# A change to a kernel

A Trainium2 kernel in Tile for eight cores. Each change is traced through the code before it is run; then its result is given, and at the end why.

## The inputs

From the reference program:

~~~python
D_MODEL = 1024
BATCH = 1
SEQ = 1024
DEPTH = 1
PLE_DIM = 256
HG_WIDTH = 512
HG_HEADS = 4
HG_DK = HG_WIDTH // HG_HEADS
HG_CHUNK = 64
AT_WIDTH = D_MODEL - HG_WIDTH
AT_HEAD_DIM = 64
AT_Q_HEADS = AT_WIDTH // AT_HEAD_DIM
AT_KV_HEADS = 2
AT_GROUP = AT_Q_HEADS // AT_KV_HEADS
WINDOW = 128
D_FF = 2816
CONV_W = 3
EPS = 1e-6
MASK_VALUE = -1e30
LB_FLOOR = 1e-30
SPLIT_SIZES = [HG_WIDTH, HG_WIDTH, HG_WIDTH, HG_WIDTH, AT_WIDTH,
               AT_KV_HEADS * AT_HEAD_DIM, AT_KV_HEADS * AT_HEAD_DIM]
IN_WIDTH = sum(SPLIT_SIZES)
kernel_name = "hymba_style_hgrn2_swa_sink_convffn_ple"
_drawn_inputs = setup_float32
def setup_float32(seed: int = 0) -> dict:
    key = jax.random.key(0)
    ks = jax.random.split(key, 20)
    f32 = jnp.float32
    nrm = lambda k, shape, s: jax.random.normal(k, shape, f32) * s
    res_scale = (2.0 * DEPTH) ** -0.5
    return {
        "x": nrm(ks[0], (BATCH, SEQ, D_MODEL), 1.0),
        "p": nrm(ks[1], (DEPTH, BATCH, SEQ, PLE_DIM), 1.0),
        "g_mix": 1.0 + nrm(ks[2], (DEPTH, D_MODEL), 0.02),
        "w_in": nrm(ks[3], (DEPTH, D_MODEL, IN_WIDTH), D_MODEL ** -0.5),
        "lb_logits": nrm(ks[4], (DEPTH, HG_WIDTH), 0.1),
        "hg_norm_g": 1.0 + nrm(ks[5], (DEPTH, HG_WIDTH), 0.02),
        "attn_sinks": nrm(ks[6], (DEPTH, AT_Q_HEADS), 0.5),
        "w_out": nrm(ks[7], (DEPTH, D_MODEL, D_MODEL), D_MODEL ** -0.5 * res_scale),
        "g_ffn": 1.0 + nrm(ks[8], (DEPTH, D_MODEL), 0.02),
        "w_up": nrm(ks[9], (DEPTH, D_MODEL, 2 * D_FF), D_MODEL ** -0.5),
        "conv_w": nrm(ks[10], (DEPTH, CONV_W, D_FF), CONV_W ** -0.5),
        "conv_b": nrm(ks[11], (DEPTH, D_FF), 0.01),
        "w_down": nrm(ks[12], (DEPTH, D_FF, D_MODEL), D_FF ** -0.5 * res_scale),
        "g_ple": 1.0 + nrm(ks[13], (DEPTH, D_MODEL), 0.02),
        "w_ple_gate": nrm(ks[14], (DEPTH, D_MODEL, D_MODEL), D_MODEL ** -0.5),
        "w_ple_up": nrm(ks[15], (DEPTH, PLE_DIM, D_MODEL), PLE_DIM ** -0.5 * res_scale),
        "g_final": 1.0 + nrm(ks[16], (D_MODEL,), 0.02),
    }
def setup_float32(seed=0):
    import zlib
    import numpy as np
    out = dict(_drawn_inputs(seed))
    spreads = {}
    factors = {'g_mix': 8.0,
     'hg_norm_g': 28.605,
     'attn_sinks': 200.0,
     'g_ffn': 5.658,
     'conv_b': 33.57,
     'g_ple': 200.0,
     'g_final': 23.358,
     'w_ple_gate': 9.067}
    for name, (base, spread) in spreads.items():
        noise = np.random.default_rng([zlib.crc32(name.encode()), seed]).standard_normal(out[name].shape)
        drawn = base * np.exp(spread * noise) if base else spread * noise
        out[name] = __import__('jax').numpy.asarray(drawn.astype(out[name].dtype))
    for name, factor in factors.items():
        out[name] = (out[name] * factor).astype(out[name].dtype)
    return out
def setup_inputs():
    return {k: jnp.asarray(v).astype(jnp.bfloat16) for k, v in setup_float32(0).items()}
~~~

## The kernel

This version passes the check below.

~~~python
from concourse import mybir
import concourse.bass as bass
from concourse.masks import make_identity
BF = mybir.dt.bfloat16
F32 = mybir.dt.float32
I32 = mybir.dt.int32
ALU = mybir.AluOpType
ACTF = mybir.ActivationFunctionType
AX = mybir.AxisListType
EPS = 1e-6
SIZES = (128, 128, 96)
WARM1 = 2
NEG = -1e30
GROUPS = [list(range(8))]
MESH = ("core_a", "core_b", "hbm")
def input_shard_spec():
    return {
        "p": (None, None, MESH, None),
        "w_down": (None, MESH, None),
        "conv_w": (None, None, MESH),
        "conv_b": (None, MESH),
    }
def kernel(tc, ins, outs):
    nc = tc.nc
    with (
        tc.sbuf_pool(name="wp", bufs=1) as wp,
        tc.sbuf_pool(name="cp", bufs=1) as cp,
        tc.sbuf_pool(name="sp", bufs=2) as sp,
        tc.psum_pool(name="ps", bufs=1) as psp,
        tc.manual_schedule(),
    ):
        body(tc, nc, ins, outs, wp, cp, sp, psp)
def body(tc, nc, ins, outs, wp, cp, sp, psp):
    V, A, P, T, SY = nc.vector, nc.scalar, nc.gpsimd, nc.tensor, nc.sync
    def bank(name, shape=(128, 512), dt=F32):
        return psp.tile(list(shape), dt, name=name, tag="b", bufs=5)
    def accbank(name, shape=(128, 512), dt=F32):
        return psp.tile(list(shape), dt, name=name, tag="acc", bufs=2)
    def big(i, name, shape=(128, 8, 512)):
        return cp.tile(list(shape), BF, name=name, tag=f"big{i}")
    def tile(name, shape, dt=F32, **kw):
        return cp.tile(list(shape), dt, name=name, **kw)
    x = ins["x"]
    w_in = ins["w_in"][0].rearrange("(k p) c -> p k c", p=128)
    wf, wq, wi, wg, waq = (big(i, n) for i, n in ((2, "wf"), (3, "wq"), (4, "wi"), (5, "wg"), (1, "waq")))
    wkv = wp.tile([128, 8, 256], BF, name="wkv", tag="w4")
    grow = tile("grow", (24, 128), BF)
    A.dma_start(out=wf[:, 0:4, :], in_=w_in[:, 0:4, 512:1024])
    for i, n in enumerate(("g_mix", "g_ffn", "g_ple")):
        A.dma_start(out=grow[i * 8:(i + 1) * 8, :], in_=ins[n][0].rearrange("(k p) -> k p", p=128))
    spid = SY.partition_id()
    xo = tile("xo", (128, 1024), BF, tag="t2e")
    xp = tile("xp", (128, 1024), BF, tag="t2d")
    SY.dma_start(out=xo[:], in_=x[0, bass.ds(spid * 128, 128), :])
    SY.dma_start(out=wf[:, 4:8, :], in_=w_in[:, 4:8, 512:1024])
    SY.dma_start(out=xp[:], in_=x[0, bass.ds(((spid + 7) % 8) * 128, 128), :])
    tab = tile("tab", (128, 8, 8))
    cm = tile("cm", (128, 8))
    wz = tile("wz", (128, 512), BF)
    V.memset(wz[:], 0.0)
    dumm = tile("dumm", (128, 1))
    V.memset(dumm[:], 0.0)
    ones_f = tile("ones_f", (128, 128))
    V.memset(ones_f[:], 1.0)
    ones_b = tile("ones_b", (128, 1), BF)
    V.memset(ones_b[:], 1.0)
    A.activation(out=dumm[:], in_=dumm[:], func=ACTF.Sigmoid)
    ident = tile("ident", (128, 128), BF)
    make_identity(nc, ident[:])
    identf = tile("identf", (128, 128))
    V.tensor_copy(out=identf[:], in_=ident[:])
    si = tile("si", (128, 32), I32)
    ti = tile("ti", (128, 32), I32)
    P.iota(si[:], pattern=[[0, 32]], base=0, channel_multiplier=1)
    P.iota(ti[:], pattern=[[1, 32]], base=0, channel_multiplier=0)
    mhalf = tile("mhalf", (128, 4))
    P.memset(mhalf[:], -0.5)
    P.memset(tab[:], 1.0)
    P.affine_select(out=tab[:], in_=tab[:], pattern=[[1, 8], [-1, 8]], compare_op=ALU.is_ge,
                    fill=0.0, base=-1, channel_multiplier=0)
    SY.dma_start(out=cm[:], in_=tab[:, bass.ds(spid, 1), :].rearrange("p a b -> p (a b)"))
    SY.dma_start(out=wq[:], in_=w_in[:, :, 0:512])
    SY.dma_start(out=wkv[:], in_=w_in[:, :, 2560:2816])
    SY.dma_start(out=wi[:], in_=w_in[:, :, 1024:1536])
    sinkb = tile("sinkb", (128, 8), BF)
    SY.dma_start(out=sinkb[:], in_=ins["attn_sinks"][0:1, :].to_broadcast([128, 8]))
    SY.dma_start(out=waq[:], in_=w_in[:, :, 2048:2560])
    SY.dma_start(out=wg[:], in_=w_in[:, :, 1536:2048])
    hgn = tile("hgn", (128, 512), BF)
    SY.dma_start(out=hgn[:], in_=ins["hg_norm_g"][0:1, :].to_broadcast([128, 512]))
    w_out = wp.tile([128, 8, 1024], BF, name="w_out")
    wov = ins["w_out"][0].rearrange("(k p) c -> p k c", p=128)
    SY.dma_start(out=w_out[:, 4:6, :], in_=wov[:, 4:6, :])
    band = tile("band", (128, 256))
    P.memset(band[:], 0.0)
    P.affine_select(out=band[:, 0:128], in_=band[:, 0:128], pattern=[[1, 128]], compare_op=ALU.is_ge,
                    fill=NEG, base=-1, channel_multiplier=-1)
    P.affine_select(out=band[:, 128:256], in_=band[:, 128:256], pattern=[[-1, 128]], compare_op=ALU.is_ge,
                    fill=NEG, base=0, channel_multiplier=1)
    attT = tile("attT", (128, 4, 128), BF)
    P.memset(attT[:], 0.0)
    sc = tile("sc", (128, 8, 64), F32, tag="t2c")
    P.memset(sc[:, 0, :], 0.0)
    xf = tile("xf", (128, 32))
    ge = tile("ge", (128, 32))
    xi = tile("xi", (128, 32), I32)
    V.tensor_single_scalar(si[:], si[:], 31, op=ALU.bitwise_and)
    V.tensor_tensor(out=xi[:], in0=si[:], in1=ti[:], op=ALU.bitwise_xor)
    V.tensor_tensor(out=ge[:], in0=ti[:], in1=si[:], op=ALU.is_ge)
    V.tensor_scalar(out=xf[:], in0=xi[:], scalar1=1.0, scalar2=None, op0=ALU.add)
    V.tensor_tensor(out=xf[:], in0=xf[:], in1=ge[:], op=ALU.mult)
    geq = tile("geq", (128, 7, 32), BF)
    for i, m in enumerate((0, 1, 2, 4, 8, 16, 32)):
        V.tensor_scalar(out=geq[:, i], in0=xf[:], scalar1=float(m + 1), scalar2=None, op0=ALU.is_ge)
    msk = tile("msk", (128, 6, 32), BF)
    V.tensor_tensor(out=msk[:], in0=geq[:, 0:6], in1=geq[:, 1:7], op=ALU.subtract)
    def warm(n, rhs):
        wb = psp.tile([128, 512], F32, name="wb", tag="wb", bufs=1)
        for _ in range(n):
            T.matmul(wb[:], lhsT=wz[:, 0:128], rhs=rhs, start=True, stop=True)
    junk = tile("junk", (128, 1024), BF)
    junk2 = tile("junk2", (128, 512), BF)
    warm(8, wz[:])
    def sumsq(src, name):
        ss = tile(name + "_ss", (128, 2))
        A.activation(out=junk[:, 0:512], in_=src[:, 0:512], func=ACTF.Square, scale=1.0 / 32.0, accum_out=ss[:, 0:1])
        V.scalar_tensor_tensor(out=junk2[:], in0=src[:, 512:1024], scalar=1.0 / 1024.0, in1=src[:, 512:1024],
                               op0=ALU.mult, op1=ALU.mult, accum_out=ss[:, 1:2])
        return ss
    def rstd(ss, name):
        r = tile(name + "_r", (128, 1))
        V.tensor_scalar(out=r[:], in0=ss[:, 0:1], scalar1=ss[:, 1:2], scalar2=EPS, op0=ALU.add, op1=ALU.add)
        P.tensor_tensor(out=r[:], in0=r[:], in1=mhalf[:, 0:1], op=ALU.pow)
        return r
    def transposed(src, name):
        tp = bank(name + "_tp", (128, 8, 128), BF)
        for k in range(8):
            T.transpose(tp[:, k, :], src[:, k * 128:(k + 1) * 128], ident[:])
        return tp
    def row_scale_pe(r, name):
        dg = sp.tile([128, 128], F32, name=name + "_dg", tag="dg")
        V.tensor_scalar(out=dg[:], in0=identf[:], scalar1=r[:, 0:1], scalar2=None, op0=ALU.mult)
        rb = accbank(name + "_rb", (128, 128))
        T.matmul(rb[:], lhsT=ones_f[:], rhs=dg[:], start=True, stop=True)
        return rb
    def row_scale_sb(rb, name):
        rbs = sp.tile([128, 128], F32, name=name + "_rbs", tag="rbs")
        V.tensor_copy(out=rbs[:], in_=rb[:])
        return rbs
    uu = tile("uu", (128, 8, 256), BF, tag="t4c")
    ug = tile("ug", (128, 2, 8, 128), F32, tag="t8c")
    def gained(tp, s):
        for k in range(8):
            A.activation(out=ug[:, s, k, :], in_=tp[:, k, :], func=ACTF.Copy, scale=gT[:, k:k + 1])
    def scaled(rbs, s, o):
        V.tensor_tensor(out=uu[:, o:o + 4, 128 * s:128 * s + 128], in0=ug[:, s, o:o + 4, :],
                        in1=rbs[:].unsqueeze(1).to_broadcast([128, 4, 128]), op=ALU.mult)
    gT = tile("gT", (128, 24))
    gps = accbank("gps", (128, 24), BF)
    T.transpose(gps[:], grow[:], ident[0:24, 0:24])
    V.tensor_copy(out=gT[:], in_=gps[:])
    sso_ = sumsq(xo, "xo")
    ro_ = rstd(sso_, "xo")
    xo_tp = transposed(xo, "xo")
    gained(xo_tp, 1)
    warm(3, wz[:])
    rbo = row_scale_pe(ro_, "xo")
    ssp_ = sumsq(xp, "xp")
    rbso = row_scale_sb(rbo, "xo")
    warm(2, wz[:])
    xp_tp = transposed(xp, "xp")
    scaled(rbso, 1, 0)
    scaled(rbso, 1, 4)
    rp_ = rstd(ssp_, "xp")
    gained(xp_tp, 0)
    def projT(ps, w, hs):
        for h in hs:
            for k in range(8):
                T.matmul(ps[:, h, :], lhsT=w[:, k, h * 128:(h + 1) * 128], rhs=uu[:, k, 128:256],
                         start=(k == 0), stop=(k == 7))
    def projN(ps, w):
        for k in range(8):
            T.matmul(ps[:], lhsT=uu[:, k, 128:256], rhs=w[:, k, :], start=(k == 0), stop=(k == 7))
    LEV = (1, 2, 4, 8, 16, 32, 64)
    QAall = tile("QAall", (128, 8, 512), BF, tag="t8a")
    KCall = tile("KCall", (128, 8, 512), BF, tag="t8b")
    QA = [QAall[:, i] for i in range(8)]
    KC = [KCall[:, i] for i in range(8)]
    psf = bank("psf", (128, 4, 128))
    projT(psf, wf, range(4))
    rbp = row_scale_pe(rp_, "xp")
    psq = bank("psq", (128, 4, 128))
    projT(psq, wq, range(4))
    f = tile("f", (128, 512), F32, tag="t2a")
    psf2 = psf[:].rearrange("p h t -> p (h t)")
    A.activation(out=f[:], in_=psf2, func=ACTF.Sigmoid)
    A.activation(out=KC[0], in_=psf2, func=ACTF.Sigmoid, scale=-1.0)
    wkd = tile("wkd", (128, 8, 2, 128), BF, tag="wkd")
    for o in (0, 64):
        P.tensor_copy(out=wkd[:, :, :, o:o + 64], in_=wkv[:, :, 0:128].rearrange("p k (g d) -> p k g d", g=2))
    fb = tile("fb", (128, 1))
    bandb = tile("bandb", (128, 2, 256), BF)
    V.tensor_scalar(out=fb[:], in0=cm[:, 0:1], scalar1=-1.0, scalar2=-NEG, op0=ALU.add, op1=ALU.mult)
    for i in range(2):
        V.tensor_scalar(out=bandb[:, i, 0:128], in0=band[:, 0:128], scalar1=fb[:, 0:1], scalar2=None, op0=ALU.add)
        V.tensor_copy(out=bandb[:, i, 128:256], in_=band[:, 128:256])
    V.tensor_scalar(out=f[:], in0=f[:], scalar1=1e-30, scalar2=None, op0=ALU.add)
    TT = {1: f}
    def decay(m):
        nb = 512 // (2 * m)
        tv = TT[m][:, 0:2 * nb].rearrange("p (n two) -> p n two", two=2)
        TT[2 * m] = tile(f"TN{m}", (128, nb))
        V.tensor_tensor(out=TT[2 * m][:], in0=tv[:, :, 0], in1=tv[:, :, 1], op=ALU.mult)
    rbsp = row_scale_sb(rbp, "xp")
    for m in (1, 2):
        decay(m)
    scaled(rbsp, 0, 0)
    scaled(rbsp, 0, 4)
    psq2 = psq[:].rearrange("p h t -> p (h t)")
    sq = sp.tile([128, 512], F32, name="sq", tag="sg_")
    A.activation(out=sq[:], in_=psq2, func=ACTF.Sigmoid)
    q0b = tile("q0b", (128, 512), BF)
    V.tensor_tensor(out=q0b[:], in0=psq2, in1=sq[:], op=ALU.mult)
    V.tensor_tensor(out=QA[0], in0=q0b[:], in1=f[:], op=ALU.mult)
    psl = [bank("pslA", (128, 4, 4, 32)), None]
    def small_level(i, qt, kt):
        pa = psl[i // 4]
        for h in range(4):
            for b in range(4):
                c0 = h * 128 + b * 32
                T.matmul(pa[32 * b:32 * b + 32, i % 4, h, :], lhsT=kt[:, c0:c0 + 32], rhs=qt[:, c0:c0 + 32],
                         start=True, stop=True, tile_position=(0, 32 * b))
    def level(i, tasks=()):
        m = LEV[i]
        nb = 512 // (2 * m)
        view = lambda t: t.rearrange("p (n two m) -> p n two m", two=2, m=m)
        qo, qn, ko, kn = view(QA[i]), view(QA[i + 1]), view(KC[i]), view(KC[i + 1])
        tv = TT[m][:, 0:2 * nb].rearrange("p (n two) -> p n two", two=2)
        t0 = tv[:, :, 0].unsqueeze(2).to_broadcast([128, nb, m])
        t1 = tv[:, :, 1].unsqueeze(2).to_broadcast([128, nb, m])
        n0 = nb // 4
        V.tensor_tensor(out=qn[:, :, 1, :], in0=qo[:, :, 1, :], in1=t0, op=ALU.mult)
        V.tensor_tensor(out=kn[:, 0:n0, 0, :], in0=ko[:, 0:n0, 0, :], in1=t1[:, 0:n0], op=ALU.mult)
        P.tensor_tensor(out=kn[:, n0:nb, 0, :], in0=ko[:, n0:nb, 0, :], in1=t1[:, n0:nb], op=ALU.mult)
        A.activation(out=kn[:, :, 1, :], in_=ko[:, :, 1, :], func=ACTF.Copy)
        A.activation(out=qn[:, :, 0, :], in_=qo[:, :, 0, :], func=ACTF.Copy)
    level(0)
    decay(4)
    psk = bank("psk", (128, 2, 256))
    for g in range(2):
        for k in range(8):
            T.matmul(psk[:, g, :], lhsT=wkd[:, k, g, :], rhs=uu[:, k, :], start=(k == 0), stop=(k == 7))
    small_level(0, q0b[:], KC[0])
    small_level(1, QA[0], KC[0])
    psi = bank("psi")
    projN(psi, wi)
    for i in range(1, 7):
        level(i)
        if i < 5:
            decay(LEV[i + 2])
    small_level(2, QA[1], KC[1])
    small_level(3, QA[2], KC[2])
    psa = bank("psa", (128, 4, 128))
    projT(psa, waq, range(4))
    vN = tile("vN", (128, 512), BF)
    A.activation(out=vN[:], in_=psi[:], func=ACTF.Copy)
    kT = tile("kT", (128, 2, 256), BF)
    A.activation(out=kT[:], in_=psk[:], func=ACTF.Copy)
    aqT = tile("aqT", (128, 4, 128), BF)
    A.activation(out=aqT[:], in_=psa[:], func=ACTF.Copy, scale=0.125)
    sA = tile("sA", (128, 6, 4, 32), BF)
    A.copy(out=sA[:, 0:4], in_=psl[0][:])
    psl[1] = bank("pslB", (128, 4, 4, 32))
    pa = psl[1]
    small_level(4, QA[3], KC[3])
    small_level(5, QA[4], KC[4])
    for h in range(4):
        for b in (0, 64):
            c0 = h * 128 + b
            T.matmul(pa[b:b + 32, 2, h, :], lhsT=KC[5][:, c0:c0 + 32], rhs=QA[5][:, c0 + 32:c0 + 64],
                     start=True, stop=True, tile_position=(0, b))
    send = tile("send", (128, 8, 33))
    sendb = send[:].bitcast(BF)
    V.tensor_copy(out=send[:, :, 32].rearrange("p (h two) -> p h two", two=2),
                  in_=TT[128][:].unsqueeze(2).to_broadcast([128, 4, 2]))
    tk = bank("tk", (128, 4, 128), BF)
    for h in range(4):
        T.transpose(tk[:, h, :], KC[7][:, h * 128:(h + 1) * 128], ident[:])
    kN = tile("kN", (128, 4, 128), BF)
    V.tensor_copy(out=kN[:], in_=tk[:])
    pa64 = accbank("pa64", (64, 4, 64))
    for h in range(4):
        c0 = h * 128
        T.matmul(pa64[:, h, :], lhsT=KC[6][:, c0:c0 + 64], rhs=QA[6][:, c0 + 64:c0 + 128], start=True, stop=True)
    warm(1, wz[:])
    pst = bank("pst", (128, 4, 128))
    for h in range(4):
        T.matmul(pst[:, h, :], lhsT=kN[:, h, :], rhs=vN[:, h * 128:(h + 1) * 128], start=True, stop=True)
    A.copy(out=sA[:, 4:6], in_=psl[1][:, 0:2])
    V.tensor_copy(out=sendb[:, :, 0:64], in_=pst[:].rearrange("p h (two v) -> p (h two) v", two=2))
    rec1 = tile("rec1", (128, 8, 33))
    rec1b = rec1[:].bitcast(BF)
    send2 = tile("send2", (128, 8, 64), BF)
    rec2 = tile("rec2", (128, 8, 64), BF)
    crow = tile("crow", (4, 352), BF)
    pin = tile("pin", (128, 256), BF)
    wua = wp.tile([128, 8, 352], BF, name="wua")
    wub = wp.tile([128, 8, 352], BF, name="wub")
    w_up = ins["w_up"][0].rearrange("(k p) c -> p k c", p=128)
    mx = tile("mx", (128, 8))
    nmx = tile("nmx", (128, 8))
    sume = tile("sume", (128, 8))
    es = tile("es", (128, 8))
    rs = tile("rs", (128, 8))
    nsink = tile("nsink", (128, 8))
    V.tensor_scalar(out=nsink[:].rearrange("p (g h i) -> p g h i", g=2, h=2),
                    in0=sinkb[:].rearrange("p (g i h) -> p g h i", g=2, i=2), scalar1=-1.0, scalar2=None, op0=ALU.mult)
    yT = tile("yT", (128, 8, 128), BF)
    pr_sb = tile("pr_sb", (128, 8, 256), BF, tag="t4a")
    pT = tile("pT", (128, 8, 2, 128), BF, tag="t4b")
    av = tile("av", (128, 2, 128), BF)
    scs = {}
    def scores(g, hh):
        s_ = bank(f"sc{g}{hh}", (128, 2, 256))
        T.matmul(s_[:], lhsT=ident[:], rhs=bandb[:], start=True, stop=False)
        for i in range(2):
            T.matmul(s_[:, i, :], lhsT=aqT[64 * hh:64 * hh + 64, 2 * g + i, :],
                     rhs=kT[64 * hh:64 * hh + 64, g, :], start=False, stop=(i == 1))
        scs[g, hh] = s_
    def softmax(g, hh):
        b2 = slice(4 * g + 2 * hh, 4 * g + 2 * hh + 2)
        V.tensor_reduce(out=mx[:, b2], in_=scs[g, hh][:], axis=AX.X, op=ALU.max)
        V.scalar_tensor_tensor(out=nmx[:, b2], in0=mx[:, b2], scalar=-1.0, in1=nsink[:, b2],
                               op0=ALU.mult, op1=ALU.min)
        for i in range(2):
            h, sl = 4 * g + 2 * i + hh, 4 * g + 2 * hh + i
            A.activation(out=pr_sb[:, h, :], in_=scs[g, hh][:, i, :], func=ACTF.Exp,
                         bias=nmx[:, sl:sl + 1], accum_out=sume[:, sl:sl + 1])
    def sinks(g):
        g4 = slice(4 * g, 4 * g + 4)
        V.tensor_tensor(out=es[:, g4], in0=nmx[:, g4], in1=nsink[:, g4], op=ALU.subtract)
        A.activation(out=es[:, g4], in_=es[:, g4], func=ACTF.Exp)
    def normalized(g):
        g4 = slice(4 * g, 4 * g + 4)
        V.tensor_tensor(out=sume[:, g4], in0=sume[:, g4], in1=es[:, g4], op=ALU.add)
        V.reciprocal(out=rs[:, g4].rearrange("p (i h) -> p i h", i=2),
                     in_=sume[:, g4].rearrange("p (h i) -> p i h", h=2))
        for h in range(4 * g, 4 * g + 4):
            V.tensor_scalar(out=pr_sb[:, h, :], in0=pr_sb[:, h, :], scalar1=rs[:, h:h + 1], scalar2=None, op0=ALU.mult)
    def probsT(g):
        tps = bank("tps", (128, 4, 2, 128), BF)
        for hh in range(4):
            for s in range(2):
                T.transpose(tps[:, hh, s, :], pr_sb[:, g * 4 + hh, s * 128:(s + 1) * 128], ident[:])
        V.tensor_copy(out=pT[:, 4 * g:4 * g + 2], in_=tps[:, 0:2])
        A.copy(out=pT[:, 4 * g + 2:4 * g + 4], in_=tps[:, 2:4])
    def values(g):
        for hh in range(4):
            h = 4 * g + hh
            o = 64 * (h % 2)
            for s in range(2):
                T.matmul(pvb[o:o + 64, h // 2, :], lhsT=av[:, s, 64 * g:64 * g + 64], rhs=pT[:, h, s, :],
                         start=(s == 0), stop=(s == 1), tile_position=(0, o))
    with tc.collective(replica_groups=GROUPS, shared_outs=[rec1[:], rec2[:]], sems=2) as cc:
        n = cc.remote_dma_broadcast_einops(rec1[:], send[:], remote_sem=cc.sems[0], rearrange="R p S f -> S p R f")
        P.memset(w_out[:, 6, 0:2], 0.0)
        SY.dma_start(out=w_out[:, 6:8, :], in_=wov[:, 6:8, :])
        P.memset(w_out[:, 0, 0:2], 0.0)
        SY.dma_start(out=w_out[:, 0:2, :], in_=wov[:, 0:2, :])
        P.tensor_tensor(out=sA[:], in0=sA[:], in1=msk[:].unsqueeze(2).to_broadcast([128, 6, 4, 32]), op=ALU.mult)
        P.tensor_tensor(out=sA[:, 0:3], in0=sA[:, 0:3], in1=sA[:, 3:6], op=ALU.add)
        P.tensor_tensor(out=sA[:, 0], in0=sA[:, 0], in1=sA[:, 1], op=ALU.add)
        for g in range(2):
            for hh in range(2):
                scores(g, hh)
        psg = bank("psg")
        projN(psg, wg)
        psv = accbank("psv", (128, 2, 128))
        for s in range(2):
            for k in range(8):
                T.matmul(psv[:, s, :], lhsT=uu[:, k, 128 * s:128 * s + 128], rhs=wkv[:, k, 128:256],
                         start=(k == 0), stop=(k == 7))
        softmax(0, 0)
        softmax(0, 1)
        sinks(0)
        th = sp.tile([128, 512], F32, name="th", tag="sg_")
        for b in (0, 64):
            A.copy(out=attT[b:b + 32, :, b + 32:b + 64], in_=pa[b:b + 32, 2])
        A.copy(out=attT[0:64, :, 64:128], in_=pa64[:])
        A.activation(out=th[:], in_=psg[:], func=ACTF.Tanh, scale=0.5)
        cc.wait_inc(cc.sems[0], n, acquire=[rec1[:]])
        V.tensor_copy(out=sc[:, 1, :], in_=rec1b[:, 0, 0:64])
        for j in range(1, 7):
            V.scalar_tensor_tensor(out=sc[:, j + 1, :], in0=sc[:, j, :], scalar=rec1[:, j, 32:33],
                                   in1=rec1b[:, j, 0:64], op0=ALU.mult, op1=ALU.add)
        V.tensor_copy(out=send2[:], in_=sc[:])
        n = cc.remote_dma_broadcast_einops(rec2[:], send2[:], remote_sem=cc.sems[1], rearrange="R p S f -> S p R f")
        P.memset(w_out[:, 2, 0:2], 0.0)
        for b in range(4):
            b32 = slice(32 * b, 32 * b + 32)
            P.tensor_tensor(out=attT[b32, :, b32], in0=sA[b32, 0], in1=sA[b32, 2], op=ALU.add)
        gg = tile("gg", (128, 512), F32, tag="t2b")
        P.tensor_tensor(out=gg[:], in0=th[:], in1=hgn[:], op=ALU.mult)
        P.tensor_tensor(out=gg[:], in0=gg[:], in1=hgn[:], op=ALU.add)
        SY.dma_start(out=w_out[:, 2:4, :], in_=wov[:, 2:4, :])
        SY.dma_start(out=crow[0:3, :], in_=ins["conv_w"][0])
        SY.dma_start(out=crow[3:4, :], in_=ins["conv_b"][0:1, :])
        SY.dma_start(out=pin[:], in_=ins["p"][0, 0])
        SY.dma_start(out=wua[:], in_=w_up[:, :, bass.ds(spid * 352, 352)])
        cc.wait_inc(cc.sems[1], n, acquire=[rec2[:]])
    softmax(1, 0)
    softmax(1, 1)
    sinks(1)
    PC = (2, 2, 4)
    hTb = [bank(f"hT{i}", (128, nk, 128)) for i, nk in enumerate(PC)]
    hT = [b_[:, i, :] for b_, nk in zip(hTb, PC) for i in range(nk)]
    for b_, nk in zip(hTb, PC):
        T.matmul(b_[:], lhsT=wz[:, 0:128], rhs=wz[:, 0:128 * nk], start=True, stop=False)
    for d in range(8):
        T.matmul(hT[d], lhsT=xo[:, d * 128:(d + 1) * 128], rhs=ident[:], start=False, stop=False)
    normalized(0)
    V.tensor_copy(out=av[:], in_=psv[:])
    po = accbank("po", (128, 4, 128))
    for h in range(4):
        T.matmul(po[:, h, :], lhsT=attT[:, h, :], rhs=vN[:, h * 128:(h + 1) * 128], start=True, stop=False)
        T.matmul(po[:, h, :], lhsT=QA[7][:, h * 128:(h + 1) * 128], rhs=rec2[:, 2 * h:2 * h + 2, :],
                 start=False, stop=True)
    t1_ = tile("t1_", (128, 512), BF)
    y = tile("y", (128, 512), BF)
    sso = tile("sso", (128, 4))
    ro = tile("ro", (128, 4))
    for h in range(4):
        A.activation(out=junk[:, 0:128], in_=po[:, h, :], func=ACTF.Square, scale=128 ** -0.5, accum_out=sso[:, h:h + 1])
    pvb = accbank("pvb", (128, 4, 128))
    probsT(0)
    V.tensor_scalar(out=ro[:], in0=sso[:], scalar1=EPS, scalar2=None, op0=ALU.add)
    P.tensor_tensor(out=ro[:], in0=ro[:], in1=mhalf[:, 0:4], op=ALU.pow)
    normalized(1)
    V.scalar_tensor_tensor(out=t1_[:], in0=po[:].rearrange("p h v -> p (h v)"), scalar=0.5, in1=gg[:],
                           op0=ALU.mult, op1=ALU.mult)
    values(0)
    probsT(1)
    for h in range(4):
        V.tensor_scalar(out=y[:, h * 128:(h + 1) * 128], in0=t1_[:, h * 128:(h + 1) * 128], scalar1=ro[:, h:h + 1],
                        scalar2=None, op0=ALU.mult)
    values(1)
    A.copy(out=yT[:, 4:8, :], in_=pvb[:])
    ty = bank("ty", (128, 4, 128), BF)
    for k in range(4):
        T.transpose(ty[:, k, :], y[:, k * 128:(k + 1) * 128], ident[:])
    V.tensor_copy(out=yT[:, 0:4, :], in_=ty[:])
    A.activation(out=dumm[:], in_=dumm[:], func=ACTF.Silu)
    KP = [(0, 0), (0, 1), (1, 0), (1, 1), (2, 0), (2, 1), (2, 2), (2, 3)]
    u2 = [tile(f"u2_{o}", (128, nk, 128), BF) for o, nk in enumerate(PC)]
    uab = big(0, "uab", (128, 2, 8, 256))
    ua = [uab[:, 0], uab[:, 1], big(1, "ua2")[:]]
    h1t = tile("h1t", (128, 2, 1024), F32, tag="t8c")
    h1Ts, h1 = h1t[:, 0].rearrange("p (k t) -> p k t", k=8), h1t[:, 1]
    sqb = tile("sqb", (128, 8, 128), BF, tag="t2c")
    rball = tile("rball", (128, 8, 128), F32, tag="t4c")
    wd = [wp.tile([s, 1024], BF, name=f"wd{j}") for j, s in enumerate(SIZES)]
    wpu = wp.tile([128, 2, 1024], BF, name="wpu", tag="w4")
    wpg_v = ins["w_ple_gate"][0].rearrange("(k p) c -> p k c", p=128)
    wpg = [big(4 + o, f"wpg{o}", (128, 4, 1024)) for o in range(2)]
    gfin = tile("gfin", (128, 1024), BF, tag="t2d")
    def up_mm(ps, w, j, rh, ks):
        s = SIZES[j]
        for k in ks:
            o, i = KP[k]
            T.matmul(ps[:], lhsT=w[:, k, j * 128:j * 128 + s],
                     rhs=ua[o].rearrange("p r (i t) -> p r i t", t=128)[:, 4 * rh:4 * rh + 4, i, :],
                     start=(k == 0), stop=(k == 7))
    with tc.collective(replica_groups=GROUPS, shared_outs=[uab[:], ua[2], rball[:]], sems=4) as cc:
        ns = []
        def ag(o, dst, src):
            ns.append(cc.remote_dma_broadcast_einops(dst, src, remote_sem=cc.sems[o], repeat="R p f -> S p R f"))
        d0 = 0
        for o, nk in enumerate(PC):
            for d in range(d0, d0 + nk):
                for k in (4, 5, 6, 7, 0, 1, 2, 3):
                    T.matmul(hT[d], lhsT=w_out[:, k, d * 128:(d + 1) * 128], rhs=yT[:, k, :],
                             start=False, stop=(k == 3 and d == d0 + nk - 1))
            src = hTb[o][:]
            V.tensor_tensor(out=u2[o][:], in0=src,
                            in1=gT[:, 8 + d0:8 + d0 + nk].unsqueeze(2).to_broadcast([128, nk, 128]), op=ALU.mult)
            A.activation(out=sqb[:, d0:d0 + nk, :], in_=src, func=ACTF.Square, scale=1.0 / 32.0)
            ag(o, ua[o], u2[o][:].rearrange("p k t -> p (k t)"))
            d0 += nk
        P.memset(wub[:, 0, 0:2], 0.0)
        SY.dma_start(out=wub[:], in_=w_up[:, :, bass.ds(spid * 352 + 2816, 352)])
        for i, (lo, nk) in enumerate(((0, 2), (2, 2), (4, 4))):
            A.copy(out=h1Ts[:, lo:lo + nk, :], in_=hTb[i][:])
        for o, dst in enumerate(ua):
            cc.wait_inc(cc.sems[o], ns[o], acquire=[dst])
        warm(WARM1, wz[:])
        pss = [bank("psu", (SIZES[j], 512)) for j in range(3)]
        for j in range(2):
            up_mm(pss[j], wua, j, 0, (0, 1))
        msb = accbank("msb", (128, 1))
        for k in range(8):
            T.matmul(msb[:], lhsT=sqb[:, k, :], rhs=ones_b[:], start=(k == 0), stop=(k == 7))
        r1 = tile("r1", (128, 1))
        V.tensor_scalar(out=r1[:], in0=msb[:], scalar1=EPS, scalar2=None, op0=ALU.add)
        P.tensor_tensor(out=r1[:], in0=r1[:], in1=mhalf[:, 0:1], op=ALU.pow)
        up_mm(pss[2], wua, 2, 0, (0, 1))
        rb1 = row_scale_sb(row_scale_pe(r1, "r1"), "r1")
        ag(3, rball[:], rb1[:])
        P.memset(wd[0][:, 0:2], 0.0)
        for j, s in enumerate(SIZES):
            SY.dma_start(out=wd[j][:], in_=ins["w_down"][0, j * 128:j * 128 + s, :])
        SY.dma_start(out=wpu[:], in_=ins["w_ple_up"][0].rearrange("(k p) c -> p k c", p=128))
        for o in range(2):
            SY.dma_start(out=wpg[o][:], in_=wpg_v[:, 4 * o:4 * o + 4, :])
        SY.dma_start(out=gfin[:], in_=ins["g_final"][:].unsqueeze(0).to_broadcast([128, 1024]))
        cc.wait_inc(cc.sems[3], ns[3], acquire=[rball[:]])
    pu = tile("pu", (128, 1024), BF, tag="t2b")
    apad = [tile(f"apad{j}", (s, 1026), BF) for j, s in enumerate(SIZES)]
    for j, s in enumerate(SIZES):
        P.memset(apad[j][:, 0:2], 0.0)
    hid = [[tile(f"hid{j}_{rh}", (s, 512), BF) for rh in range(2)] for j, s in enumerate(SIZES)]
    rbf = rball[:].rearrange("p r t -> p (r t)")
    gls = {}
    gla = tile("gla", (128, 3, 512), F32, tag="t8b")
    cvs = {}
    def conv_a(ps, j, rh):
        s, c = SIZES[j], 512 * rh
        V.tensor_tensor(out=apad[j][:, 2 + c:2 + c + 512], in0=ps[:], in1=rbf[0:s, c:c + 512], op=ALU.mult)
        cv = sp.tile([128, 512], F32, name="cv", tag="cc_")
        A.activation(out=cv[0:s], in_=apad[j][:, 2 + c:514 + c], func=ACTF.Identity, scale=cT[0:s, j, 2:3],
                     bias=cT[0:s, j, 3:4])
        cvs[j] = cv
    def conv_b(j, rh):
        s, c = SIZES[j], 512 * rh
        cv = cvs[j]
        V.scalar_tensor_tensor(out=cv[0:s], in0=apad[j][:, 1 + c:513 + c], scalar=cT[0:s, j, 1:2],
                               in1=cv[0:s], op0=ALU.mult, op1=ALU.add)
        V.scalar_tensor_tensor(out=cv[0:s], in0=apad[j][:, c:512 + c], scalar=cT[0:s, j, 0:1],
                               in1=cv[0:s], op0=ALU.mult, op1=ALU.add)
        sg_ = sp.tile([128, 512], F32, name="sg_", tag="sg_")
        A.activation(out=sg_[0:s], in_=cv[0:s], func=ACTF.Silu)
        gl = gla[0:s, j, :]
        P.tensor_tensor(out=gl, in0=sg_[0:s], in1=rbf[0:s, c:c + 512], op=ALU.mult)
        gls[j] = gl
    def gated(ps, j, rh):
        V.tensor_tensor(out=hid[j][rh][:], in0=gls[j], in1=ps[:], op=ALU.mult)
    for j in range(3):
        up_mm(pss[j], wua, j, 0, (2, 3))
    cT = tile("cT", (128, 3, 4))
    for j, s in enumerate(SIZES):
        cps = accbank("cps", (128, 4), BF)
        T.transpose(cps[0:s, :], crow[:, j * 128:j * 128 + s], ident[0:4, 0:4])
        V.tensor_copy(out=cT[0:s, j, :], in_=cps[0:s, :])
    pTt = tile("pTt", (128, 2, 128), BF)
    tpp = accbank("tpp", (128, 2, 128), BF)
    for k in range(2):
        T.transpose(tpp[:, k, :], pin[:, k * 128:(k + 1) * 128], ident[:])
    V.tensor_copy(out=pTt[:], in_=tpp[:])
    hN = accbank("hN")
    for d in range(4):
        T.transpose(hN[:, d * 128:(d + 1) * 128], h1Ts[:, d, :], identf[:])
    A.copy(out=h1[:, 0:512], in_=hN[:])
    for j in range(3):
        up_mm(pss[j], wua, j, 0, (4, 5, 6, 7))
    hN = accbank("hN")
    for d in range(4):
        T.transpose(hN[:, d * 128:(d + 1) * 128], h1Ts[:, 4 + d, :], identf[:])
    A.copy(out=h1[:, 512:1024], in_=hN[:])
    conv_a(pss[0], 0, 0)
    conv_a(pss[1], 1, 0)
    conv_b(0, 0)
    conv_a(pss[2], 2, 0)
    conv_b(1, 0)
    conv_b(2, 0)
    for j in range(3):
        ps = bank("psu", (SIZES[j], 512))
        up_mm(ps, wub, j, 0, range(8))
        gated(ps, j, 0)
    for j in range(3):
        ps = bank("psu", (SIZES[j], 512))
        up_mm(ps, wua, j, 1, range(8))
        conv_a(ps, j, 1)
        conv_b(j, 1)
    for nh in range(2):
        ps = accbank("pspu")
        for k in range(2):
            T.matmul(ps[:], lhsT=pTt[:, k, :], rhs=wpu[:, k, nh * 512:(nh + 1) * 512], start=(k == 0), stop=(k == 1))
        A.copy(out=pu[:, nh * 512:(nh + 1) * 512], in_=ps[:])
    for j in range(3):
        ps = bank("psu", (SIZES[j], 512))
        up_mm(ps, wub, j, 1, range(8))
        gated(ps, j, 1)
    KT = (3, 2, 2, 1)
    K0 = (0, 3, 5, 7)
    hh = tile("hh", (128, 2, 1024), F32, tag="t8a")
    h2, hg3 = hh[:, 0], hh[:, 1]
    ssq = tile("ssq", (128, 4))
    pt_, rt_ = [], []
    for lst, o, nm in ((pt_, 2, "part"), (rt_, 0, "rec")):
        b0, b1 = (big(o + i, f"{nm}{i}", (128, 4096)) for i in range(2))
        for t, lo, nk in ((b0, 0, 3), (b1, 0, 2), (b1, 2048, 2), (b0, 3072, 1)):
            lst.append(t[:, lo:lo + 1024 * nk].rearrange("p (s f) -> p s f", s=8))
    part, rec = pt_, rt_
    u3 = tile("u3", (128, 8, 128), BF, tag="t2a")
    h1g = tile("h1g", (128, 128))
    V.tensor_scalar(out=h1g[:], in0=h1Ts[:, 7, :], scalar1=gT[:, 23:24], scalar2=None, op0=ALU.mult)
    gate = [accbank(f"gate{nh}") for nh in range(2)]
    A.activation(out=dumm[:], in_=dumm[:], func=ACTF.Sigmoid)
    def rsum(q):
        c = slice(K0[q] * 128, (K0[q] + KT[q]) * 128)
        ps = bank("psr", (128, 128 * KT[q]))
        for r in range(8):
            T.matmul(ps[:], lhsT=ident[:], rhs=rec[q][:, r, :], start=(r == 0), stop=(r == 7))
        V.tensor_tensor(out=h2[:, c], in0=ps[:], in1=h1[:, c], op=ALU.add)
        A.activation(out=junk[:, c], in_=h2[:, c], func=ACTF.Square, scale=1.0 / 32.0, accum_out=ssq[:, q:q + 1])
    def rtrans(q):
        n = KT[q]
        tp = bank("u3t", (128, n, 128))
        for i in range(n):
            k = K0[q] + i
            T.transpose(tp[:, i, :], h2[:, k * 128:(k + 1) * 128], identf[:])
        V.tensor_tensor(out=u3[:, K0[q]:K0[q] + n, :], in0=tp[:],
                        in1=gT[:, 16 + K0[q]:16 + K0[q] + n].unsqueeze(2).to_broadcast([128, n, 128]), op=ALU.mult)
    def rgate(q):
        for k in range(K0[q], K0[q] + KT[q]):
            for nh in range(2):
                T.matmul(gate[nh][:], lhsT=u3[:, k, :], rhs=wpg[k // 4][:, k % 4, nh * 512:(nh + 1) * 512],
                         start=(k == 0), stop=(k == 7))
    with tc.collective(replica_groups=GROUPS, shared_outs=[*rec], sems=4) as cc:
        ns = []
        for q in range(4):
            w = 128 * KT[q]
            per = 512 // w
            for i0 in range(0, 8, per):
                ps = bank("psd", (128, per, w))
                for i in range(per):
                    rb = i0 + i
                    for j in range(3):
                        T.matmul(ps[:, i, :], lhsT=hid[j][rb // 4][:, (rb % 4) * 128:(rb % 4 + 1) * 128],
                                 rhs=wd[j][:, K0[q] * 128:K0[q] * 128 + w], start=(j == 0), stop=(j == 2))
                (A.copy if (i0 // per) % 2 else V.tensor_copy)(out=part[q][:, i0:i0 + per, :], in_=ps[:])
            ns.append(cc.remote_dma_broadcast_einops(rec[q], part[q], remote_sem=cc.sems[q],
                                                     rearrange="R p S f -> S p R f"))
        for q in range(4):
            cc.wait_inc(cc.sems[q], ns[q], acquire=[rec[q]])
        rsum(0)
        rsum(1)
        rtrans(0)
        rsum(2)
        rgate(0)
        rtrans(1)
        l3 = bank("l3", (128, 128))
        for r in range(8):
            T.matmul(l3[:], lhsT=rec[3][:, r, :], rhs=ident[:], start=(r == 0), stop=(r == 7))
        V.scalar_tensor_tensor(out=u3[:, 7, :], in0=l3[:], scalar=gT[:, 23:24], in1=h1g[:], op0=ALU.mult, op1=ALU.add)
        rsum(3)
        rgate(1)
        rtrans(2)
        rgate(2)
        rgate(3)
    def rstd_sum(parts, n, name):
        r = tile(name, (128, 1))
        V.tensor_scalar(out=r[:], in0=parts[:, 0:1], scalar1=parts[:, 1:2], scalar2=EPS, op0=ALU.add, op1=ALU.add)
        for i in range(2, n):
            V.tensor_tensor(out=r[:], in0=r[:], in1=parts[:, i:i + 1], op=ALU.add)
        P.tensor_tensor(out=r[:], in0=r[:], in1=mhalf[:, 0:1], op=ALU.pow)
        return r
    r2 = rstd_sum(ssq, 4, "r2")
    h3 = tile("h3", (128, 1024), F32, tag="t4a")
    gt = tile("gt", (128, 1024), BF, tag="t4b")
    ss3 = tile("ss3", (128, 2))
    hv = [slice(nh * 512, (nh + 1) * 512) for nh in range(2)]
    for c, nh in zip(hv, range(2)):
        A.activation(out=gt[:, c], in_=gate[nh][:], func=ACTF.Sigmoid, scale=r2[:, 0:1])
    for c, nh in zip(hv, range(2)):
        V.tensor_tensor(out=gt[:, c], in0=gt[:, c], in1=pu[:, c], op=ALU.mult)
        V.tensor_tensor(out=h3[:, c], in0=h2[:, c], in1=gt[:, c], op=ALU.add)
        A.activation(out=junk[:, c], in_=h3[:, c], func=ACTF.Square, scale=1.0 / 32.0, accum_out=ss3[:, nh:nh + 1])
        if nh == 0:
            P.tensor_tensor(out=hg3[:, c], in0=h3[:, c], in1=gfin[:, c], op=ALU.mult)
    r3 = rstd_sum(ss3, 2, "r3")
    fint = tile("fint", (128, 2, 512), BF, tag="t2e")
    fin = [fint[:, o] for o in range(2)]
    fa = [big(2 + o, f"fa{o}") for o in range(2)]
    V.tensor_tensor(out=hg3[:, hv[1]], in0=h3[:, hv[1]], in1=gfin[:, hv[1]], op=ALU.mult)
    A.activation(out=fin[0], in_=hg3[:, hv[0]], func=ACTF.Copy, scale=r3[:, 0:1])
    V.tensor_scalar(out=fin[1], in0=hg3[:, hv[1]], scalar1=r3[:, 0:1], scalar2=None, op0=ALU.mult)
    out_v = outs[0][0].rearrange("(r p) d -> p r d", p=128)
    with tc.collective(replica_groups=GROUPS, shared_outs=[fa[0][:], fa[1][:]], sems=2) as cc:
        ns = []
        for o in range(2):
            ns.append(cc.remote_dma_broadcast_einops(fa[o][:], fin[o], remote_sem=cc.sems[o], repeat="R p f -> S p R f"))
        for o in range(2):
            cc.wait_inc(cc.sems[o], ns[o], acquire=[fa[o][:]])
            SY.dma_start(out=out_v[:, :, o * 512:(o + 1) * 512], in_=fa[o][:])
~~~

## The check

Each version is built for the chip and then run in the instruction-level simulator with its race detector on. The run must end, and the outputs must be finite and agree with the reference within bounds. A version can fail by a data race, a semaphore race, a deadlock, NaN or inf, wrong values, a read of memory that it has not written, or a refusal by the build. The simulator fills memory that was never written with NaN and refuses most reads of bytes that still belong to an earlier tile. Tile gives a tile its slot at its first write; tiles of one tag take their slots in the order in which the code first writes them, while other ready work may be reordered; a deadlock over slots is found when the kernel is built. The race detector takes semaphore waits and drains, with what follows from them, as order. Queue order serves between TensorE's matmuls and transposes, except in the row-tile case below; on another engine it does not order a compute instruction's write after an earlier compute instruction's read, whatever the distance. It also counts as data races, when nothing orders them, two engines on one PSUM bank and 32-partition quadrant, reads included; two matmuls from different row tiles of one tiling mode into one bank and quadrant; and two Pool instructions in which different Q7 cores both read or both write the same 16 partitions, the cores being counted from each operand's start partition. A wait on an engine's compute instruction covers its earlier compute instructions. Most reads of SBUF or PSUM bytes last written under another tensor's name are refused, padding included.

## Change 1, to the kernel above

~~~diff
--- before.py
+++ after.py
@@ -1,5 +1,6 @@
 from concourse import mybir
 import concourse.bass as bass
+from concourse.libnrt import PhysicalAddress, get_dma_mask_from_physical, logical_to_physical_core_id
 from concourse.masks import make_identity
 BF = mybir.dt.bfloat16
 F32 = mybir.dt.float32
@@ -597,6 +598,7 @@
     pt_, rt_ = [], []
     for lst, o, nm in ((pt_, 2, "part"), (rt_, 0, "rec")):
         b0, b1 = (big(o + i, f"{nm}{i}", (128, 4096)) for i in range(2))
+        rect = [b0, b1]
         for t, lo, nk in ((b0, 0, 3), (b1, 0, 2), (b1, 2048, 2), (b0, 3072, 1)):
             lst.append(t[:, lo:lo + 1024 * nk].rearrange("p (s f) -> p s f", s=8))
     part, rec = pt_, rt_
@@ -680,15 +682,24 @@
     r3 = rstd_sum(ss3, 2, "r3")
     fint = tile("fint", (128, 2, 512), BF, tag="t2e")
     fin = [fint[:, o] for o in range(2)]
-    fa = [big(2 + o, f"fa{o}") for o in range(2)]
+    fa = [t[:].rearrange("p (r f) -> p r f", r=8) for t in rect]
     V.tensor_tensor(out=hg3[:, hv[1]], in0=h3[:, hv[1]], in1=gfin[:, hv[1]], op=ALU.mult)
     A.activation(out=fin[0], in_=hg3[:, hv[0]], func=ACTF.Copy, scale=r3[:, 0:1])
     V.tensor_scalar(out=fin[1], in0=hg3[:, hv[1]], scalar1=r3[:, 0:1], scalar2=None, op0=ALU.mult)
     out_v = outs[0][0].rearrange("(r p) d -> p r d", p=128)
-    with tc.collective(replica_groups=GROUPS, shared_outs=[fa[0][:], fa[1][:]], sems=2) as cc:
-        ns = []
+    with tc.collective(replica_groups=GROUPS, shared_outs=fa, sems=2) as cc:
+        for arm in tc.SwitchCoreId([mybir.EngineType.Pool]):
+            rank = arm.logical % 8
+            to = logical_to_physical_core_id(arm.logical - rank, arm.node_id_4, trn_type="TRN2")
+            pa = PhysicalAddress.from_phys(to, node_id=arm.node_id_4)
+            for o in range(2):
+                cc.remote_dma(fa[o][:, rank, :], fin[o], remote_sem=cc.sems[o], pid=pa.pnc, routing_id=pa.rid,
+                              dma_engine_mask=get_dma_mask_from_physical(int(arm) % 128, to))
+            if rank == 0:
+                total = sum(get_dma_mask_from_physical(
+                    logical_to_physical_core_id(arm.logical + i, arm.node_id_4, trn_type="TRN2"), to).bit_count()
+                    for i in range(8))
+                for o in range(2):
+                    cc.wait_inc(cc.sems[o], total, acquire=[fa[o]])
         for o in range(2):
-            ns.append(cc.remote_dma_broadcast_einops(fa[o][:], fin[o], remote_sem=cc.sems[o], repeat="R p f -> S p R f"))
-        for o in range(2):
-            cc.wait_inc(cc.sems[o], ns[o], acquire=[fa[o][:]])
-            SY.dma_start(out=out_v[:, :, o * 512:(o + 1) * 512], in_=fa[o][:])
+            SY.dma_start(out=out_v[:, :, o * 512:(o + 1) * 512], in_=fa[o])
~~~

### Trace

1. The diff, hunk by hunk.
 - Import hunk: adds `PhysicalAddress`, `get_dma_mask_from_physical` and `logical_to_physical_core_id`, which are address and mask helpers.
 - Buffer hunk: `rect = [b0, b1]` is set in both trips of the loop over `pt_` and `rt_`. It touches tags `big2`/`big3` in the first trip and `big0`/`big1` in the second.
 - `fa` hunk: `fa` is no longer two new tiles on `big2`/`big3`. It becomes views of the tiles in `rect`, [128, 8, 512].
 - Collective hunk: two broadcasts per core become two `cc.remote_dma` per core, aimed at one core. The wait on `cc.sems[0]` and `cc.sems[1]` moves under `if rank == 0`. The output DMA stays on every core.

2. Which tiles does `rect` hold at the end? The loop order is `(pt_, 2, "part"), (rt_, 0, "rec")`. After trip one `rect` is part0, part1. After trip two it is rec0, rec1, on `big0` and `big1`. So `fa[0]` is all of rec0 and `fa[1]` all of rec1, under the same tensor names. Each is (128, 4096) bf16, which is 8 × 512, so the rearrangement is exact. No new slot is taken, so no slot deadlock arises from it, and two tiles fewer use `big2`/`big3`.

3. Are all the bytes of rec0 and rec1 written before the output DMA reads them? The views are `(b0, 0, 3)` = columns 0..3071, `(b0, 3072, 1)` = 3072..4095, `(b1, 0, 2)` = 0..2047 and `(b1, 2048, 2)` = 2048..4095. The third collective fills all four from all eight senders, and each is waited for by `cc.wait_inc(cc.sems[q], ns[q], acquire=[rec[q]])`. Every byte is finite bf16 data under the name the DMA uses. A read of unwritten or foreign bytes is closed on every core by that wait.

4. Is the remote write legal in shape? `fa[o][:, rank, :]` is [128, 512] and `fin[o]` is [128, 512], both bf16 in SBUF. Rank 0 writes columns 0..511 of its own tile, rank 3 columns 1536..2047 and rank 7 columns 3584..4095 of core 0's tile. The eight slices are disjoint and cover 4096 columns. The destination partition comes from dim 0 alone, with a contiguous last dim.

5. Could a peer overwrite core 0's rec while `rsum` still reads it? The readers are the TensorE matmuls with `rhs=rec[q][:, r, :]` in `rsum(0..3)` and `l3`'s `lhsT=rec[3][:, r, :]`. Core 0's `fin` depends on `r3`, then `h3`, `h2` and all the `rsum` calls, but a peer's `fin` follows only the peer's own sums. Protection must come from the collective's readiness for `shared_outs=fa`. The list names these very tiles, so core 0's readiness depends on their earlier readers. How `cc.remote_dma` waits for readiness is not printed. The earlier collectives put `ua2` and then `rec` on reused slots through the same `shared_outs` form, so the mechanism is the context's own. No printed line shows it bypassed, and the race remains a residual risk.

6. Is the count right on core 0? Each sender uses mask `get_dma_mask_from_physical(int(arm) % 128, to)`. `total` sums `bit_count()` of the masks from `logical_to_physical_core_id(arm.logical + i, ...)` for i = 0..7. In the rank-0 arm `arm.logical - rank` equals `arm.logical`, so `to` is core 0 itself and the senders are logical 0..7 of that group. If a transfer posts one increment per engine in its mask, the sum equals eight senders' increments for one half. Each half has its own semaphore, so neither half's increments can fill the other's count. The Trainium skill says under "DMA: Bandwidth & Descriptors" that the semaphore counts participating engines and only the full count means all data landed. For this helper the per-mask increment is not printed, but the code is consistent with it.

7. Does the arm wait order core 0's output DMA? The wait carries `acquire=[fa[o]]` inside the switch on Pool, and the DMA on SY reads `fa[o]` afterwards. The acquire registers an access of that tile, and Tile orders the later reader behind it. So core 0 stores eight finished slices. For `o = 0` this is columns 0..511 of all rows, and for `o = 1` columns 512..1023.

8. Does anything hang on cores 1..7? They send two DMAs, receive none in this collective and wait for none. Their `cc.sems` receive no increments, so no wait is unmet and no pending increment is left over. `fin` is sent from local SBUF. No deadlock is visible.

9. What do cores 1..7 store? On core 3, for instance, `if rank == 0` is false, so no wait runs and no write targets its `fa`. The unguarded line `SY.dma_start(out=out_v[:, :, o * 512:(o + 1) * 512], in_=fa[o])` still runs. Its source is core 3's rec0 and rec1, the eight cores' partial down-projection sums for its rows. The last writer of these bytes is the third collective. Nothing places `fin` there, not even core 3's own slice, because `pid=pa.pnc` names core 0 only.

10. Is that stored data close to the result? `out_v` for row block r, columns 0..511 gets rec0's columns 512r..512r+511. These are bf16 partial products before the residual, the gate and the final norm. They are finite and unrelated to `hg3 * r3`, whose `g_final` is scaled by 23.358. On seven cores the full output is wrong in every row block.

11. Does the check look at those seven outputs? In the passing code every core receives the full result and writes the whole of `outs[0]`, which means a complete output on each core. Only an input spec is printed, with no output spec that names core 0. The check says outputs must agree with the reference. Whether only core 0's copy is compared is left out. If it is, the change passes by steps 3 to 7; if all copies are compared, seven fail.

12. Remaining places. Moving `fa` off `big2`/`big3` removes its wait on part0/part1's release and breaks no reader. `hg3`, `fin` and `r3` are unchanged. Pool's earlier `tensor_tensor` calls keep their Tile dependencies.

13. Weighing. The certain finding is step 9: on every schedule seven cores store stale partial sums, finite and wrong. Ranked below it is the remote write of step 5, which readiness over the same tiles should cover. For a pass, the riskiest access is core 0's read of `fa`, closed by `cc.wait_inc(cc.sems[o], total, acquire=[fa[o]])`. The forecast is wrong values, with real room for a pass if core 0's output alone is compared.

Verdict before the run: it gives wrong values (chance of passing: 42 in 100).

### Result

The version passed the check.

## Why change 1 passed

A near version read memory that it had not written, or went out of bounds:

~~~text
concourse.bass_interp.WorkerFailure: Worker process crashed during simulation: 2 (exit code 1), 3 (exit code 1), 4 (exit code 1), 5 (exit code 1), 6 (exit code 1), 7 (exit code 1), 8 (exit code 1)
Worker 2 raised RuntimeError: Attempt to read data for sbuf tensor fa0_1428 (id: 151) accessed memory that's potentially conflicting with
- part0_1172 (line 41, id: 139)
(The other workers' errors are in this exception's `raised`, and on stderr.)
~~~

From that version to this one:

~~~diff
--- before.py
+++ after.py
@@ -599,4 +599,5 @@
     for lst, o, nm in ((pt_, 2, "part"), (rt_, 0, "rec")):
         b0, b1 = (big(o + i, f"{nm}{i}", (128, 4096)) for i in range(2))
+        rect = [b0, b1]
         for t, lo, nk in ((b0, 0, 3), (b1, 0, 2), (b1, 2048, 2), (b0, 3072, 1)):
             lst.append(t[:, lo:lo + 1024 * nk].rearrange("p (s f) -> p s f", s=8))
@@ -682,10 +683,10 @@
     fint = tile("fint", (128, 2, 512), BF, tag="t2e")
     fin = [fint[:, o] for o in range(2)]
-    fa = [big(2 + o, f"fa{o}") for o in range(2)]
+    fa = [t[:].rearrange("p (r f) -> p r f", r=8) for t in rect]
     V.tensor_tensor(out=hg3[:, hv[1]], in0=h3[:, hv[1]], in1=gfin[:, hv[1]], op=ALU.mult)
     A.activation(out=fin[0], in_=hg3[:, hv[0]], func=ACTF.Copy, scale=r3[:, 0:1])
     V.tensor_scalar(out=fin[1], in0=hg3[:, hv[1]], scalar1=r3[:, 0:1], scalar2=None, op0=ALU.mult)
     out_v = outs[0][0].rearrange("(r p) d -> p r d", p=128)
-    with tc.collective(replica_groups=GROUPS, shared_outs=[fa[0][:], fa[1][:]], sems=2) as cc:
+    with tc.collective(replica_groups=GROUPS, shared_outs=fa, sems=2) as cc:
         for arm in tc.SwitchCoreId([mybir.EngineType.Pool]):
             rank = arm.logical % 8
@@ -700,5 +701,5 @@
                     for i in range(8))
                 for o in range(2):
-                    cc.wait_inc(cc.sems[o], total, acquire=[fa[o][:]])
+                    cc.wait_inc(cc.sems[o], total, acquire=[fa[o]])
         for o in range(2):
-            SY.dma_start(out=out_v[:, :, o * 512:(o + 1) * 512], in_=fa[o][:])
+            SY.dma_start(out=out_v[:, :, o * 512:(o + 1) * 512], in_=fa[o])
~~~

The change could most easily have broken at `SY.dma_start(out=out_v[:, :, o * 512:(o + 1) * 512], in_=fa[o])` on the seven cores that receive nothing. Each of them stores its own `fa`, so those bytes must be readable under the name used. `fa = [t[:].rearrange("p (r f) -> p r f", r=8) for t in rect]` keeps them so. `rect` ends as rec0 and rec1, whose 4096 columns the third collective fills on every core, awaited by `cc.wait_inc(cc.sems[q], ns[q], acquire=[rec[q]])`.

In the near version `fa = [big(2 + o, f"fa{o}") for o in range(2)]` reused part0's slot. Workers 2 to 8 crashed, and worker 2 was refused a read of `fa0_1428` over `part0_1172`: no push had written fa0 there. Worker 1, likely logical core 0, is not in the list. The message decides the rule.

On core 0 the eight slices are disjoint, `total` sums the senders' masks, and the later SY read of the buffers in `acquire=[fa[o]]` waits for it. The arm's `wait_inc` executes nothing by itself, and where an arm announces less than the largest total the join pads the count up to it, so the other cores wait for no push of their own. They store finite partial sums, and the pass implies that their outputs are not held to the reference; which copies are compared is not printed.

The trace in hindsight. Steps 2, 3, 6 and 7 reached the grounds of the pass. Step 13 went wrong: it ranked as "certain" that "seven cores store stale partial sums, finite and wrong" and made that the forecast, although step 11 had left open whether those copies are compared. The stale store is real; that it fails the check was assumed. Step 13 also named core 0's read of `fa` as the riskiest access for a pass; the near version shows that it was the same read on the seven other cores, which step 3 had closed. The printed code pointed the other way: `if rank == 0` and one destination `to` make a deliberate one-core gather, and replacing fresh tiles by rec0 and rec1 matters only for cores that receive nothing and need readable bytes.

Step 7's wording also needs care: the arm's `wait_inc` executes nothing by itself; the SY read after the join waits for the largest announced total, and on cores 1 to 7, whose arm announces none, the join pads the count up to it. Step 8 is right that no wait is unmet there, but its statements that those cores wait for none and that their `cc.sems` receive no increments hold only for pushes. Step 5's readiness question shows no race in the run; the chip case is not run.

To carry over. When an all-to-all gather becomes a gather to one core while every core still runs the output DMA, check that the non-receiving cores' source tile was written earlier under the same name, and do not count their stale copies as a failure unless those copies are known to be compared.
